# Gated short convolution and mLSTM layers over prompt and sample tokens

A Trainium2 kernel in Tile, and a series of changes to it. Each change is traced through the code, then its result is given.

`trunk` carries 576 token columns, 512 of the prompt and 64 of eight samples, through two layers, with the operands of the large matmuls split into high and low float32r parts whose products accumulate in PSUM. Intermediate tensors are staged in DRAM tiles such as `xcs`, `vps`, `vss` and `kss` and are fetched back for the recurrent layer, where `gate_rows` and `gate_columns` prepare the gates and `decay_scores` multiplies scores by masked exponentials. The sample tokens are handled in two halves `u` of 32 tokens, each token copied four times so that a half fills 128 partitions. VectorE, ScalarE and GpSimd share the elementwise work. Tile derives the semaphores from the tile accesses and reuses the slots of each tag, while `tc.issue_after` adds issue-order edges.

## The inputs

The reference program's inputs, by name, type and shape:

~~~text
x_prompt: float32 [1, 512, 1024]
x_sample: float32 [8, 8, 1024]
state_conv_a: float32 [1, 8, 2, 2048]
state_conv_b: float32 [1, 8, 3, 2048]
state_C: float32 [1, 8, 4, 512, 512]
state_n: float32 [1, 8, 4, 512]
state_m: float32 [1, 8, 4]
norm_w: float32 [2, 1024]
final_norm_w: float32 [1024]
a_w_in: float32 [1, 1024, 8192]
a_conv_w: float32 [1, 3, 2048]
a_w_out: float32 [1, 2048, 1024]
b_w_in: float32 [1, 1024, 4096]
b_conv_w: float32 [1, 4, 2048]
b_conv_b: float32 [1, 2048]
b_w_q: float32 [1, 2048, 2048]
b_w_k: float32 [1, 2048, 2048]
b_w_v: float32 [1, 2048, 2048]
b_w_if: float32 [1, 6144, 8]
b_b_if: float32 [1, 8]
b_skip: float32 [1, 2048]
b_onorm_w: float32 [1, 2048]
b_w_out: float32 [1, 2048, 1024]
~~~

## The kernel

This version passes the check below. Parts that the changes do not touch are left out, as marked.

~~~python
from collections import deque
from contextlib import ExitStack, nullcontext
import numpy as np
import concourse.bass as bass
from concourse import mybir
F32 = mybir.dt.float32
F32R = mybir.dt.float32r
BF16 = mybir.dt.bfloat16
AF = mybir.ActivationFunctionType
ALU = mybir.AluOpType
PSUM = bass.MemoryType.PSUM
DRAM = bass.MemoryType.DRAM
P = 128
D = 1024
W = 2048
KD = D // P
NW = W // P
NH = 4
NP = 512
NS = 64
NT = NP + NS
BIG = 2.0 ** 100
KSCALE = 512.0 ** -0.5
HALVES = ((0, 256, 256), (256, 576, 512))
COLS = {}
# ... lines 26 to 31 left out
NCOL = _n
CST = {}
# ... lines 34 to 38 left out
NCST = _n
N_SLOT = 70
HT = NT // 2
PACE = 3.45
NSQ = 4
# ... lines 44 to 46 left out
LAG = 6
AHEAD = 2
FH = 2
SECOND = tuple(range(2, 16))
FI = 1
EARLY = 3.45
NEARLY = 10
SLOTS = {}
WARM = 28
KEEP = 3
def trunk(tc, io):
    nc = tc.nc
    ctx = ExitStack()
    with ctx:
        act = ctx.enter_context(tc.tile_pool(name="act", bufs=N_SLOT))
        wpool = ctx.enter_context(tc.tile_pool(name="wpool", bufs=2))
        const = ctx.enter_context(tc.tile_pool(name="const", bufs=1))
        small = ctx.enter_context(tc.tile_pool(name="small", bufs=2))
        accs = [None, None]
        bank_tag = ["blk"]
        def accumulators(name, blocks=None):
# ... lines 68 to 71 left out
            for i in (0, 1) if blocks else (1,):
                stack = ctx.enter_context(ExitStack())
                accs[i] = stack, stack.enter_context(tc.tile_pool(name=f"{name}{i}", bufs=4, space=PSUM))
        loads = {}
        def load_buffers(tag, name, bufs=None):
            for t in ("C", "raw") if tag == "raw" else ("C",):
                if t in loads:
                    loads.pop(t)[0].close()
            stack = ctx.enter_context(ExitStack())
            loads[tag] = stack, stack.enter_context(tc.tile_pool(name=name, bufs=1)), bufs
        def load_tile(name, tag):
            uid[0] += 1
            return loads[tag][1].tile([P, 2, 512], F32, name=f"{name}{uid[0]}", tag=tag, bufs=loads[tag][2])
        dram = ctx.enter_context(tc.tile_pool(name="dram", bufs=1, space=DRAM))
        uid = [0]
        layer0 = [False]
        def X(n=NT, name="x"):
            uid[0] += 1
            if layer0[0]:
                return loads["C"][1].tile([P, n], F32, name=f"{name}{uid[0]}", tag="X", bufs=7)
            if name == "pu":
                return T(n, name=name)
            return loads["C"][1].tile([P, n], F32, name=f"{name}{uid[0]}", tag=name, bufs=3 if name == "ws" else 1)
        def T(n=NT, dt=F32, name="t"):
            uid[0] += 1
            SLOTS[f"{name}{uid[0]}"] = n
            return act.tile([P, n], dt, name=f"{name}{uid[0]}", tag="T")
        def R(n=NT, name="r"):
            return T(n, F32R, name)
        def mm(name="mm"):
            uid[0] += 1
            return accs[1][1].tile([P, 1024], F32, name=f"{name}{uid[0]}", tag="mm", bufs=2)
        def block(name="blk"):
            uid[0] += 1
            return accs[0][1].tile([P, 512], F32, name=f"{name}{uid[0]}", tag="blk", bufs=4)[:, 0:HT]
        def bank(name="b"):
            uid[0] += 1
            return accs[bank_tag[0] == "b1"][1].tile([P, 512], F32, name=f"{name}{uid[0]}", tag=bank_tag[0], bufs=4)
        def S(shape, dt=F32, name="s", bufs=2):
            uid[0] += 1
            return small.tile(shape, dt, name=f"{name}{uid[0]}", tag=name, bufs=bufs)
        def flat(acc, n=NT):
            return acc[:, 256:256 + n]
# ... lines 115 to 118 left out
        cols = const.tile([P, NCOL], F32, name="cols")
        cst = const.tile([P, NCST], F32, name="cst")
        g16 = const.tile([16, 42], F32, name="g16")
        def col(name, i=0):
            return cols[:, COLS[name] + i:COLS[name] + i + 1]
        def c(name, a=0, b=None):
            o, n = CST[name]
            return cst[:, o + a:o + (n if b is None else b)]
# ... lines 127 to 137 left out
        def later_load(**kw):
            with tc.issue_after(latest[0]):
                load(**kw)
        work = deque()
        def run(n=1):
            for _ in range(min(n, len(work))):
                work.popleft()()
        slow = deque()
        def drip():
            if slow:
                slow.popleft()()
# ... lines 149 to 158 left out
        def weight_tile():
            return load_tile("wr", "raw").rearrange("p a (k x) -> p (a k) x", x=P)
        def split_weights(raw, i, keep=False):
            if keep:
                hi, lo = [R(512, n).rearrange("p (k x) -> p k x", x=P) for n in ("kh", "kl")]
            else:
                uid[0] += 1
                hi = wpool.tile([P, 4, P], F32R, name=f"wh{uid[0]}", tag="hi", bufs=4)
                lo = wpool.tile([P, 4, P], F32R, name=f"wl{uid[0]}", tag="lo", bufs=4)
# ... lines 168 to 170 left out
        def raw_weights(chunk):
            raw = weight_tile()
            latest[0] = load(out=raw, in_=io["wts"][chunk]).ins
            return raw
        def weights(chunk, keep=False, raw=None):
            if raw is None:
                raw = raw_weights(chunk)
            return [split_weights(raw, i, keep) for i in range(2)]
        def step(acc, w, xs, k, first, last, parts=HALVES):
            hi, lo = w[k // 4]
            xh, xl = xs[k]
            for p, (a, x) in enumerate(((hi, xh), (hi, xl), (lo, xh))):
                for i, j, o in parts:
                    nc.tensor.matmul(acc[:, o:o + j - i], a[:, k % 4, :], x[:, i:j], start=(first and k == 0 and p == 0),
                                     stop=(last and k == 7 and p == 2))
# ... lines 186 to 196 left out
        def gemm(chunk0, nchunk, xs, pops=()):
            acc = mm("acc")
            for c_ in range(nchunk):
                products(acc, weights(chunk0 + c_), xs[8 * c_:8 * c_ + 8], c_ == 0, c_ == nchunk - 1, pops)
            return acc
        def parts_of(src):
            uid[0] += 1
            n = src.shape[1]
            hi, lo = [wpool.tile([P, n, P], F32R, name=f"w{t[0]}{uid[0]}", tag=t if n == 4 else t[0] + "x",
# ... lines 206 to 209 left out
        def mixed(xa, xb):
            a, b = T(name="fa"), T(name="fb")
            nc.vector.tensor_tensor(a[:, 0:HT], xa[:, 0:HT], xa[:, HT:NT], ALU.subtract)
            nc.vector.tensor_tensor(a[:, HT:NT], xb[:, HT:NT], a[:, 0:HT], ALU.add)
            nc.vector.tensor_tensor(b[:, 0:HT], xa[:, HT:NT], xb[:, HT:NT], ALU.subtract)
            nc.vector.tensor_tensor(b[:, HT:NT], xb[:, 0:HT], a[:, HT:NT], ALU.subtract)
            return split(a), split(b)
        def blocks_of(a, b, b11, xb):
            (ah, al), (bh, bl), (xh, xl) = a, b, xb
            f, g = slice(0, HT), slice(HT, NT)
            return {"t1": (ah[:, f], al[:, f]), "t2": (ah[:, g], al[:, g]), "t3": (bh[:, f], bl[:, f]),
                    "t4": (bh[:, g], bl[:, g]), "b11": b11, "b21": (xh[:, f], xl[:, f]), "b22": (xh[:, g], xl[:, g])}
        def forms(xa, xb):
            a, b = mixed(xa, xb)
            o = R(name="hl")
            nc.scalar.copy(o[:, 0:HT], xa[:, 0:HT])
            nc.vector.tensor_tensor(o[:, HT:NT], xa[:, 0:HT], o[:, 0:HT].bitcast(F32), ALU.subtract)
            return blocks_of(a, b, (o[:, 0:HT], o[:, HT:NT]), split(xb))
        ahead_of = {}
        def block_sums(r1, r2, n):
            a11, a12, a21, a22 = [r[:, i:n:2, :] for r in (r1, r2) for i in range(2)]
            s1, s2 = ([X(512, name="ws").rearrange("p (k x) -> p k x", x=P) for _ in range(2)] if n == 8 else
                      X(512, name="ws").rearrange("p (s k x) -> s p k x", s=2, x=P))
            nc.vector.tensor_tensor(s1, a21, a22, ALU.add)
            nc.vector.tensor_tensor(s2, s1, a11, ALU.add)
            return a11, a12, a21, a22, s1, s2
        def block_weights(c1, c2, six=False):
            if layer0[0]:
                r1, r2 = weight_tile(), weight_tile()
# ... lines 239 to 273 left out
            def add_up(out, block_):
                for g in groups:
                    tt(g[out], g[out], g[block_], ALU.add)
# ... lines 277 to 343 left out
        def mark(w, x):
            for b in [block("mark") for _ in range(4)]:
                nc.tensor.matmul(b, w, x, start=True, stop=True)
# ... lines 347 to 359 left out
        def gemm_pair(c1, c2, fs, xs, out1, out2, mid=None, then=None, pops=0):
            if (c1, c2) not in ahead_of:
                block_weights(c1, c2)
            block_pair(c1, c2, fs, xs, out1, out2, False, mid, then, pops)
# ... lines 364 to 372 left out
        def sumsq(ssq, x, first, eng=nc.vector):
            if first:
                nc.scalar.activation(ssq, x, AF.Square)
            else:
                q = T(name="sq")
                nc.scalar.activation(q, x, AF.Square)
                eng.tensor_tensor(ssq, ssq, q, ALU.add)
        last_diag, last_sum = [], []
        def rms_columns(ssq, b, fast=False):
            n = ssq[0].shape[1] // b
            sums = bank("sums")[0:b, 0:n]
# ... lines 384 to 412 left out
            def first():
                nc.scalar.activation(cv, u, AF.Copy, scale=taps[h])
                nc.vector.tensor_copy(ext[:, :, h:h + 8], u[:, NP:NT].rearrange("p (b t) -> p b t", t=8))
            def tap(s):
                nc.vector.scalar_tensor_tensor(cv[:, s:NP], u[:, 0:NP - s], taps[h - s], cv[:, s:NP],
                                               ALU.mult, ALU.add)
                nc.vector.scalar_tensor_tensor(cs, ext[:, :, h - s:h - s + 8], taps[h - s], cs, ALU.mult, ALU.add)
            return [first] + [lambda s=s: tap(s) for s in range(1, n)]
        def conv(*args):
            for go in conv_steps(*args):
                go()
        load(out=cols, in_=io["cols"])
        half_ = const.tile([P, 8], F32, name="half")
        nc.gpsimd.memset(half_, -0.5)
        warm = const.tile([P, 256], BF16, name="warm")
        nc.vector.memset(warm, 0.0)
        def warm_up(n):
            b = bank("warm")
            for _ in range(n):
                ins = nc.tensor.matmul(b[:, 0:256], warm[:, 0:128], warm, start=True, stop=True).ins
            return ins
# ... lines 434 to 466 left out
        def raw_product(acc, w=None):
            if w is not None:
                products(acc, w, h1, True, True)
            raws.append(T(name="raw"))
            return nc.scalar.copy(raws[-1], flat(acc)).ins
        fs = []
        def first_blocks(j):
            for x, i in ((xs[2 * j], 2 * j), (xs[2 * j + 1], 2 * j + 1)):
                nc.vector.tensor_scalar(x, x, col("norm0", i), None, ALU.mult)
            b11 = [x[:, 0:HT] for x in h1[2 * j]]
            fs.append(blocks_of(*mixed(xs[2 * j], xs[2 * j + 1]), b11, h1[2 * j + 1]))
# ... lines 478 to 492 left out
        cpa = const.tile([P, NW, 2], F32, name="cpa")
# ... lines 494 to 502 left out
            def gated(u=u, c_=cx[0], x=cx[1]):
                nc.vector.tensor_tensor(c_, c_, rb2, ALU.mult)
                nc.vector.tensor_tensor(u, x, c_, ALU.mult)
            def saved(u=u, cv=cv, f=f):
                nc.gpsimd.tensor_copy(cpa[:, f, :], u[:, NP - 2:NP])
                nc.vector.tensor_tensor(cv, cv, rb, ALU.mult)
# ... lines 509 to 531 left out
            def product(i):
                if f == 0:
                    return raws[i]
                acc = mm("acc")
                products(acc, weights(4 * f + i, raw=zb[i - 2]), h1, True, True)
                return flat(acc)
# ... lines 538 to 554 left out
        x1s = dram.tile([KD, P, NT], F32, name="x1s")
        ssq = T(name="ssq")
        h2 = []
        for m in range(KD):
            acc = gemm(64 + 2 * m, 2, ya)
            x = T(name="x")
            load(out=x, in_=io["xT"][m])
            nc.vector.tensor_tensor(x, flat(acc), x, ALU.add)
            store(out=x1s[m], in_=x)
            h2.append(split(x, col("norm1", m)))
            sumsq(ssq, x, m == 0)
        cpb = const.tile([P, NW, 3], F32, name="cpb")
        xcs = dram.tile([NW, P, NT], F32, name="xcs")
# ... lines 568 to 578 left out
        for f in range(NW):
            if f % 4 == 0:
                ext = T(352, name="ext")
                load(out=ext, in_=io["exb"][f // 4])
            ext_f = ext[:, 88 * (f % 4):88 * (f % 4) + 88].rearrange("p (b t) -> p b t", t=11)
            if f < 2:
# ... lines 585 to 600 left out
            def begin(f=f, u=u, ext_f=ext_f, cv=cv):
                cv.append(T(name="xc"))
                cv.extend(conv_steps(cv[0], u, ext_f, [col(f"cb{j}", f) for j in range(4)]))
                cv[1]()
            def end(f=f, u=u, ext=ext, cv=cv):
                nc.gpsimd.tensor_copy(cpb[:, f, :], u[:, NP - 3:NP])
                nc.scalar.activation(cv[0], cv[0], AF.Silu, bias=col("cbias", f))
                store_act(out=xcs[f], in_=cv[0])
                if f % 4 == 3:
                    store(out=io["exb_out"][f // 4], in_=ext)
                if f == NW - 1:
                    store(out=io["cpb_out"], in_=cpb)
            slow.extend([begin] + [lambda s=s, cv=cv: cv[s]() for s in (2, 3, 4)] + [end])
            if f >= LAG:
# ... lines 615 to 619 left out
        def gates(group, tiles):
            w = S([P, P], name="wif")
            later_load(out=w, in_=io["wif"][group])
            for a, b, _ in HALVES:
                g = bank("g")
                for j in range(4):
                    nc.tensor.matmul(g[32 * j:32 * j + 32, 0:b - a], w[:, 32 * j:32 * j + 32], tiles[j][:, a:b],
                                     start=True, stop=True)
                if (a, group) == (0, 0) or (b, group) == (NT, 0):
                    nc.vector.tensor_copy(gacc[:, a:b], g[:, 0:b - a])
                else:
                    nc.vector.tensor_tensor(gacc[:, a:b], g[:, 0:b - a], gacc[:, a:b], ALU.add)
        def spread(t, dup, copy=nc.gpsimd.tensor_copy):
            for u in range(2):
                copy(dup[:, 128 * u:128 * u + 128].rearrange("p (s x) -> p s x", s=4),
                     t[:, NP + 32 * u:NP + 32 * u + 32].unsqueeze(1).broadcast_to([P, 4, 32]))
        def by_token(t, scale, prompt, sample):
            pa, pb = bank("ta"), bank("tb")
            for it in range(4):
                nc.tensor.transpose(pa[:, 128 * it:128 * it + 128], t[:, 128 * it:128 * it + 128], ident)
            nc.tensor.transpose(pb[0:NS, 0:128], t[:, NP:NT], ident)
            ta, tb = T(512, name="ta"), T(128, name="tb")[0:NS, :]
            nc.scalar.activation(ta, pa, AF.Copy, scale=scale)
            nc.vector.tensor_scalar(tb, pb[0:NS, 0:128], scale, None, ALU.mult)
            store_act(out=prompt, in_=ta.rearrange("p (i d) -> p i d", d=128))
            store(out=sample, in_=tb)
        def copies(t, u):
            return t[32 * u:32 * u + 32, :].unsqueeze(0).broadcast_to([4, 32, 512])
        vps = [dram.tile([P, 4, 512], F32, name=f"vps{h}") for h in range(NH)]
        kps = [dram.tile([4, P, 512], F32, name=f"kps{h}") for h in range(NH)]
        vss = [dram.tile([NS, 512], F32, name=f"vss{h}") for h in range(NH)]
        kss = [dram.tile([NS, 512], F32, name=f"kss{h}") for h in range(NH)]
        xc, fc = [], []
        accumulators("acc1")
        bank_tag[0] = "b1"
        mark(xm[0][0][:, 0:P], xm[0][0][:, 0:HT])
        def later_tile(f):
            x = T(name="x")
            later_load(out=x, in_=xcs[f])
            return x
        def mixed_load(j):
            xa, xb = later_tile(2 * j), later_tile(2 * j + 1)
            return lambda: fc.append(forms(xa, xb))
        def mixed_blocks(j):
            mixed_load(j)()
        def tokens(h, dt, v):
            s = slice(128 * dt, 128 * dt + 128)
            work.append(lambda: by_token(v, 1.0, vps[h][:, :, s], vss[h][:, s]))
        for h in range(NH):
            vt = []
            for dt in (0, 2):
                f = 4 * h + dt
                pair = [T(name="v") for _ in range(2)]
                gemm_pair(96 + 2 * f, 98 + 2 * f, fm, xm, *pair, mid=[lambda j=j: mixed_blocks(j) for j in range(4)] if f == NW - 2 else None,
                          then=(100 + 2 * f, 102 + 2 * f) if f < NW - 2 else (176, 178))
                for i, v in enumerate(pair):
                    vt.append(v)
                    tokens(h, dt + i, v)
# ... lines 678 to 682 left out
        FAR = (3, 0, 1)
        far = {h: [dram.tile([P, 512], F32, name=f"far{h}{i}") for i in range(3)] for h in FAR}
        nst = const.tile([P, NH, 2, 4, 4], F32, name="nst")
        def query_norm(st, dt, q):
            if dt == 0:
                st["qn"] = S([P, P], name="qn", bufs=3)
                nc.gpsimd.memset(st["qn"], 0.0)
            t = S([P, 64], name="qm")
            v = [a.rearrange("p (u g t) -> p u g t", u=2, t=8) for a in (q[:, NP:NT], t)]
            o = st["qn"].rearrange("p (g x) -> p g x", x=32)
            nc.gpsimd.tensor_tensor(v[1], v[0], nst[:, st["h"], :, dt, :].unsqueeze(3).broadcast_to([P, 2, 4, 8]), ALU.mult)
            for u in range(2):
                d = o[:, :, 8 * u:8 * u + 8]
                if dt:
                    nc.gpsimd.tensor_tensor(d, d, v[1][:, u], ALU.add)
                else:
                    nc.gpsimd.tensor_copy(d, v[1][:, u])
        later_load(out=nst.rearrange("p h u d g -> p (h u d g)"), in_=io["nst"])
        def unit(h, u, dt):
            uid[0] += 1
            halves = []
            for i in range(2):
                t = load_tile("c", "C")
                later_load(out=t, in_=io["cs"][(h * 2 + u) * 4 + dt][:, 2 * i:2 * i + 2])
                halves.append(t)
            return halves
# ... lines 709 to 752 left out
        def second_norm(ms):
            for m in ms:
                nc.vector.scalar_tensor_tensor(xs[m], xs[m], col("norm1", m), rb, ALU.mult, ALU.mult)
                h2.append(split(xs[m]))
# ... lines 757 to 759 left out
        def meet(h, i):
            query_state(heads[h], waiting.pop(), i)
            n = met.index((h, i)) + 1
            if n < len(met):
                waiting.append(unit(met[n][0], *divmod(met[n][1], 4)))
        heads = [dict(h=h, kt=[], qt=[], kd=[], qp=[]) for h in range(NH)]
        order = [4 * h + dt for h in (3, 0, 1, 2) for dt in range(4)]
        for h in (3, 0, 1, 2):
            st = heads[h]
            for dt in range(4):
# ... lines 770 to 793 left out
                if dt % 2 == 0:
                    qpt = T(512, name="qp")
                    nc.gpsimd.memset(qpt, 0.0)
                    st["qp"].append(qpt.rearrange("p (d x) -> p d x", d=2))
                query_norm(st, dt, q)
                for u in range(2):
                    nc.gpsimd.tensor_copy(
                        st["qp"][-1][:, dt % 2, 128 * u:128 * u + 128].rearrange("p (g x) -> p g x", x=32)[:, :, 8 * u:8 * u + 8],
                        q[:, NP + 32 * u:NP + 32 * u + 32].rearrange("p (g t) -> p g t", t=8))
# ... lines 803 to 810 left out
            if h in (3, 0, 1):
                slow.extend(lambda h=h, i=i: meet(h, i) for i in range(8))
        accumulators("acc2", False)
        load_buffers("raw", "raw2", 2)
        load_buffers("C", "states2", 6)
# ... lines 816 to 826 left out
        def silu(out, src):
            with tc.issue_after(table[0]):
                last_silu[:] = [nc.scalar.activation(out, src, AF.Silu).ins]
        def silu_table():
            with tc.issue_after(last_exp[0].ins):
                table.append(nc.scalar.preload_act_table_set("silu_and_others").ins)
            raw_z.extend(t for h in range(NH) for t in zs[h])
        keep = T(name="keep")
        load(out=keep[0:16, :], in_=io["keep"])
        G = {}
        def bt(ap):
            return ap.rearrange("p (b t) -> p b t", t=8)
        def gt(ap):
            return ap.rearrange("p (g t) -> p g t", t=8)
        rows = [T(name=n)[0:16, :] for n in ("ig", "fg", "t1", "lf")]
        rows += [T(512, name="bun"), T(384, name="bs"), T(256, name="sm")[0:16, :]]
        for t in rows:
            nc.gpsimd.memset(t, 0.0)
        nc.gpsimd.memset(rows[5][32:48, 0:128], 1.0)
        Rs, Rp, pick = R(name="Rs"), R(128, name="Rp"), const.tile([48, 16], F32R, name="pick")
        for t in (Rs, Rp, pick):
            nc.scalar.activation(t[0:48, :], cst[0:48, 0:t.shape[1]], AF.Copy, scale=0.0)
        for i in (0, 32):
            nc.scalar.copy(pick[i:i + 16, :], ident[i:i + 16, i:i + 16])
        def gate_rows():
            ig, fg, t1, lf, bun, bs, sm = rows
            Rh, Rl, bh, bl = Rs[0:16, :], Rs[32:48, :], Rp[0:16, :], Rp[32:48, :]
            B, M, Rr = fg, t1, lf
            for a, b, _ in HALVES:
                g = bank("gs")
                nc.tensor.matmul(g[0:64, 0:b - a], c("sel"), gacc[:, a:b], start=True, stop=True)
                nc.vector.tensor_scalar(fg[:, a:b], g[32:48, 0:b - a], g16[:, 1:2], None, ALU.add)
                nc.vector.tensor_scalar(ig[:, a:b], g[0:16, 0:b - a], g16[:, 0:1], None, ALU.add)
            nc.vector.scalar_tensor_tensor(t1, fg, -1.0, fg, ALU.mult, ALU.max)
            nc.scalar.activation(t1, t1, AF.Exp, scale=-1.0)
            nc.vector.tensor_scalar(lf, t1, 1.0, None, ALU.add)
            nc.vector.scalar_tensor_tensor(t1, lf, 1.0, t1, ALU.subtract, ALU.subtract)
            nc.scalar.activation(lf, lf, AF.Ln)
            nc.vector.tensor_tensor(t1, lf, t1, ALU.subtract)
            nc.vector.scalar_tensor_tensor(lf, fg, 0.0, t1, ALU.min, ALU.subtract)
            nc.vector.tensor_tensor_scan(B, keep[0:16, :], lf, 0.0, ALU.mult, ALU.add)
            nc.vector.tensor_tensor_scan(M[:, 0:NP], lf[:, 0:NP], ig[:, 0:NP], 0.0, ALU.add, ALU.max)
            for b in range(8):
                s = slice(NP + 8 * b, NP + 8 * b + 8)
                nc.vector.tensor_tensor_scan(M[:, s], lf[:, s], ig[:, s], g16[:, 2 + b:3 + b], ALU.add, ALU.max)
            store(out=io["m_out"], in_=M)
            nc.vector.tensor_tensor(Rr, B, M, ALU.subtract)
            nc.vector.tensor_copy(Rh, Rr)
            nc.vector.tensor_tensor(Rl, Rr, Rh.bitcast(F32), ALU.subtract)
            nc.vector.tensor_tensor(bun[0:16, :], ig[:, 0:NP], B[:, 0:NP], ALU.subtract)
            nc.scalar.activation(bun[32:48, :], M[:, 0:NP], AF.Exp, scale=-1.0)
            nc.scalar.activation(bun[64:80, :], bun[0:16, :], AF.Exp, bias=Rr[:, NP - 1:NP])
            s_a, s_wl, s_wi, s_t = [sm[:, 64 * i:64 * i + 64] for i in range(4)]
            nc.vector.tensor_tensor(s_a, ig[:, NP:NT], B[:, NP:NT], ALU.subtract)
            nc.vector.tensor_tensor(bt(s_wl), bt(s_a), bt(Rr[:, NP:NT])[:, :, 7:8].broadcast_to([16, 8, 8]), ALU.add)
            nc.vector.tensor_tensor(bt(s_wi), bt(Rr[:, NP:NT]), g16[:, 2:10].unsqueeze(2).broadcast_to([16, 8, 8]), ALU.add)
            nc.scalar.activation(sm[:, 64:192], sm[:, 64:192], AF.Exp)
            nc.scalar.activation(s_t, M[:, NP:NT], AF.Exp, scale=-1.0)
            for u in range(2):
                tok = slice(32 * u, 32 * u + 32)
                def perm(row):
                    return bs[row:row + 16, 0:128].rearrange("p (g x) -> p g x", x=32)[:, :, 8 * u:8 * u + 8]
                def dupd(row):
                    return bs[row:row + 16, 128 + 128 * u:256 + 128 * u].rearrange("p (s x) -> p s x", s=4)
                nc.vector.tensor_copy(perm(0), gt(Rr[:, NP + 32 * u:NP + 32 * u + 32]))
                for t, r in ((bh, Rh), (bl, Rl)):
                    nc.vector.tensor_copy(t[:, 0:128].rearrange("p (g x) -> p g x", x=32)[:, :, 8 * u:8 * u + 8],
                                          gt(r[:, NP + 32 * u:NP + 32 * u + 32].bitcast(F32)))
                nc.gpsimd.tensor_copy(dupd(0), s_a[:, tok].unsqueeze(1).broadcast_to([16, 4, 32]))
                nc.vector.tensor_copy(perm(32), gt(s_t[:, tok]))
                nc.vector.tensor_copy(perm(64), gt(s_wi[:, tok]))
                nc.gpsimd.tensor_copy(dupd(32), s_wl[:, tok].unsqueeze(1).broadcast_to([16, 4, 32]))
            dw = S([16, 4, 8], name="dw", bufs=1)
            nc.vector.tensor_tensor(dw, g16[:, 10:42].rearrange("p (h b) -> p h b", b=8),
                                    bt(s_wi)[:, :, 7].unsqueeze(1).broadcast_to([16, 4, 8]), ALU.mult)
            G.update(bun=bun, bs=bs, dw=dw)
        def gate_columns():
            pc = bank("pc")
            for i in range(4):
                nc.tensor.transpose(pc[:, 80 * i:80 * i + 80], G["bun"][0:80, 128 * i:128 * i + 128], ident[0:80, 0:80])
            colp = S([P, 320], name="colp", bufs=1)
            nc.vector.tensor_copy(colp, pc[:, 0:320])
            pc = bank("pc")
            for i in range(3):
                nc.tensor.transpose(pc[:, 80 * i:80 * i + 80], G["bs"][0:80, 128 * i:128 * i + 128], ident[0:80, 0:80])
            nc.tensor.matmul(pc[:, 240:272], c("ones")[0:16, :], G["dw"].rearrange("p h b -> p (h b)"),
                             start=True, stop=True)
            cols_ = S([P, 272], name="cols", bufs=1)
            nc.vector.tensor_copy(cols_, pc[:, 0:272])
            G.update(p=colp.rearrange("p (i r) -> p i r", r=80), cols=colp, s=cols_[:, 0:240].rearrange("p (i r) -> p i r", r=80),
                     dec=cols_[:, 240:272])
        masks = R(512, name="masks")
        nc.scalar.copy(masks[:, 0:128], ident)
        nc.scalar.copy(masks[:, 128:256], c("causal"))
        nc.scalar.copy(masks[:, 256:512], c("smask"))
        last_exp = []
        def decay_scores(h, t):
            eye = masks[:, 0:128]
            def onehot(r):
                return pick[:, r:r + 1].broadcast_to([48, P])
            blocks = ((0, 0, 512, 0), (1, 0, 384, 1), (1, 384, 512, 3), (2, 0, 256, 2))
            d, e = bank("d"), T(512, name="e")
            for _, a, b, jt in [x for x in blocks if x[0] == t]:
                nc.tensor.matmul(d[:, a:a + 128], eye, masks[:, 128:256], start=True, stop=False)
                nc.tensor.matmul(d[:, a:a + 128], onehot(4 * h + jt), Rs[0:48, 128 * jt:128 * jt + 128], start=False, stop=True)
                if jt < 3:
                    nc.tensor.matmul(d[:, a + 128:b], onehot(4 * h + jt), Rs[0:48, 128 * jt + 128:NP], start=True, stop=True)
                last_exp[:] = [nc.scalar.activation(e[:, a:b], d[:, a:b], AF.Exp, bias=G["p"][:, jt, 4 * h + jt:4 * h + jt + 1])]
            if t == 2:
                for u in range(2):
                    s = slice(256 + 128 * u, 384 + 128 * u)
                    nc.tensor.matmul(d[:, s], eye, masks[:, s], start=True, stop=False)
                    nc.tensor.matmul(d[:, s], onehot(4 * h), Rp[0:48, :], start=False, stop=True)
                    last_exp[:] = [nc.scalar.activation(e[:, s], d[:, s], AF.Exp, bias=G["s"][:, 1 + u, 4 * h:4 * h + 1])]
            if h not in Sc:
                Sc[h] = fetched.pop(("S", h))
            nc.vector.tensor_tensor(Sc[h][t], Sc[h][t], e, ALU.mult)
        seln = const.tile([P, 4], F32R, name="seln")
        with tc.issue_after(last_q):
            nc.scalar.copy(seln, c("seln"))
        def stack(src, scale, lows, out):
            hi = R(512, "sth")[:, 0:src.shape[1]]
            if scale is not None:
                nc.scalar.activation(src, src, AF.Copy, scale=scale)
            nc.scalar.copy(hi, src)
            nc.vector.scalar_tensor_tensor(out, hi.bitcast(F32), lows, src, ALU.mult, ALU.add)
        fetched = {}
        def fetch(name, *srcs, n=512):
            fetched[name] = []
            for src in srcs:
                t = T(n, name="ld")
                load(out=t, in_=src)
                fetched[name].append(t)
        def fetch_values(h):
            fetch(("v", h), *[vps[h][:, jt, :] for jt in range(4)])
        def fetch_stack(h):
            fetch(("vs", h), *[copies(vss[h], u) for u in range(2)])
        def value_stack(h):
            st = heads[h]
            st["vst"] = []
            for raw in fetched.pop(("vs", h)):
                o = R(514, "vst")
                stack(raw, None, c("v_low"), o[:, 0:512])
                nc.scalar.copy(o[:, 512:514], c("v_one"))
                st["vst"].append(o)
        def key_stack(h, u):
            st = heads[h]
            raw, = fetched.pop(("ks", h, u))
            o = R(512, "kst")
            stack(raw, G["s"][:, 1 + u, 32 + 4 * h:33 + 4 * h], c("k_low"), o)
# ... lines 977 to 979 left out
            t = S([P, 4, 4], name="ns")
            nc.gpsimd.tensor_tensor(t, nst[:, h, u], G["dec"][:, 8 * h + 4 * u:8 * h + 4 * u + 4].unsqueeze(1)
                                    .broadcast_to([P, 4, 4]), ALU.mult)
            nc.vector.tensor_tensor(nst[:, h, u], pn[:, 0:16].rearrange("p (d g) -> p d g", g=4), t, ALU.add)
            st[u] = [R(512, "km") for _ in range(4)]
            for g, t in enumerate(st[u]):
                nc.scalar.activation(t, o.bitcast(F32), AF.Copy, scale=c("gmask", g, g + 1))
        ORDER = (2, 0, 1, 3)
# ... lines 988 to 990 left out
        def load_half(n):
            if n < 2 * len(units):
                h, u, dt = units[n // 2]
                i = n % 2
                uid[0] += 1
                t = load_tile("c", "C")
                later_load(out=t, in_=io["cs"][(h * 2 + u) * 4 + dt][:, 2 * i:2 * i + 2])
                halves[n] = t
        def store_half(after=None):
            while behind:
                n, t = behind.pop(0)
                h, u, dt = units[n // 2]
                ins = store(out=io["cs_out"][(h * 2 + u) * 4 + dt][:, 2 * (n % 2):2 * (n % 2) + 2], in_=t).ins
                if after is not None:
                    tc.add_manual_dep(ins, after.name, mybir.DependencyInfo(mybir.DependencyClass.NoSync,
                                                                            mybir.DependencyReason.DATA))
        def piece(n):
            h, u, dt = units[n // 2]
            i = n % 2
            st = heads[h]
            if i == 0:
                if "vst" not in st:
                    value_stack(h)
                if u not in st:
                    key_stack(h, u)
                m = n // 8 + 1
                j = (ORDER[m // 2], m % 2) if m < 8 else None
                if dt == 0 and j:
                    fetch(("ks", *j), copies(kss[j[0]], j[1]))
                    if j[1] == 0 and "vst" not in heads[j[0]] and ("vs", j[0]) not in fetched:
                        fetch_stack(j[0])
                if dt == 3 and j:
                    key_stack(*j)
                if h == 2:
                    query_state(st, [halves[n], halves[n + 1]], 4 * u + dt)
            load_half(n + 2)
            kst, vst, dec, ct = st[u], st["vst"][u], G["dec"], halves.pop(n)
            o = 8 * h + 4 * u + 2 * i
            for j in range(2):
                r = bank("r")
                nc.tensor.matmul(r, kst[2 * i + j][:, 128 * dt:128 * dt + 128], vst[:, 0:512], start=True, stop=True)
# ... lines 1032 to 1039 left out
        def finish(h):
            while any(x[0] == h for x in stream):
                stream.popleft()[1]()
        def prep_values(h, jt):
            t = fetched[("v", h)][jt]
            a, b = R(514, "vh"), R(512, "vl")
            nc.scalar.copy(a[:, 0:512], t)
# ... lines 1047 to 1057 left out
        def preps(h):
            work.extend(lambda jt=jt: prep_values(h, jt) for jt in range(4))
            work.extend(lambda t=t: prep_scores(h, t) for t in range(4))
            work.append(lambda: "vst" in heads[h] or value_stack(h))
        def weighted_keys(h, dt):
# ... lines 1063 to 1068 left out
            heads[h][("kw", dt)] = hi, lo
        def wide(acc, w3, vs, first, last):
            (wh, wl), (vh, vl) = w3, vs
            for p, (w, b) in enumerate(((wh, vh), (wl, vh), (wh, vl))):
                n = 258 if p < 2 else 256
                ends = dict(start=(first and p == 0), stop=(last and p == 2))
                nc.tensor.matmul(acc[:, 256:512], w, b[:, 0:256], **ends)
                nc.tensor.matmul(acc[:, 512:512 + n], w, b[:, 256:256 + n], skip_group_check=True, **ends)
        def numerators(h, it):
            st = heads[h]
            nums = st.setdefault("nums", [])
            acc = mm("num")
            for jt in range(it + 1):
                t, o = ((0, 0), (1, 0), (2, 0), (1, 384))[jt]
                o += 128 * (it - jt)
                wide(acc, [x[:, o:o + 128] for x in st["p"][t]], st["v"][jt], jt == 0, jt == it)
                tick(0.7)
            t = T(514, name="num")
# ... lines 1087 to 1101 left out
        def head_norm(h):
# ... lines 1103 to 1117 left out
            nc.vector.tensor_scalar(vv, vv, 1e-5, None, ALU.add)
            nc.gpsimd.tensor_tensor(sc, vv, half_[:, 0:5], ALU.pow)
            nc.vector.tensor_tensor(sc, sc, rq, ALU.mult)
            nc.vector.scalar_tensor_tensor(tt, mv[:, :, 0], -1.0, sc, ALU.mult, ALU.mult)
# ... lines 1122 to 1154 left out
        def split_out(f):
            y2[f] = split(y2[f])
        def final_state(h, dt):
            st = heads[h]
            acc = mm("cp")
            for jt in range(4):
                wide(acc, [x[:, 128 * jt:128 * jt + 128] for x in st[("kw", dt)]], st["v"][jt], jt == 0, jt == 3)
                tick(0.7)
            t = T(514, name="cp")
            nc.scalar.copy(t, flat(acc, 514))
            store_act(out=io["cp_out"][4 * h + dt], in_=t)
        def fetch_keys(h, dt):
            fetch(("k", h, dt), kps[h][dt])
        x2 = []
        def fetch_x(m):
            fetch(("x1", m), x1s[m], n=NT)
        def first_half(m, pops=()):
            if m + 1 < KD:
                fetch_x(m + 1)
            x, = fetched.pop(("x1", m))
            acc = mm("acc")
            products(acc, weights(208 + 2 * m), y2[0:8], True, True, pops)
            nc.vector.tensor_tensor(x, flat(acc), x, ALU.add)
            x2.append(x)
        with tc.issue_after(last_q):
            nc.scalar.preload_act_table_set("natural_log_exp_and_others")
        run(len(work))
        if 0 in far:
            fetch(("S", 0), *far[0])
        fetch_values(0)
        fetch_stack(0)
        fetch_stack(2)
        fetch(("ks", 2, 0), copies(kss[2], 0))
        load_half(0)
        load_half(1)
        gate_rows()
        st = heads[2]
        work.extend(lambda dt=dt: scores(st, dt) for dt in range(4))
        work.extend(lambda u=u: sample_scores(st, u) for u in range(2))
        z_tile((2, 5))
        z_tile((1, 3, 5, 7))
        value_stack(0)
        value_stack(2)
        work.append(gate_columns)
        z_tile((4,))
        clock[:] = EARLY, EARLY
        for jt in range(4):
            prep_values(0, jt)
        for dt in range(2):
            fetch_keys(0, dt)
        def decays(h):
            work.extend(lambda t=t: decay_scores(h, t) for t in range(3))
        decays(0)
        z_tile((1, 3, 5))
        if 1 in far:
            fetch(("S", 1), *far[1])
        decays(1)
        work.extend(lambda t=t: prep_scores(0, t) for t in range(4))
        z_tile((0, 1, 2, 3, 4, 5, 6))
        for h in range(NH):
# ... lines 1215 to 1223 left out
            if h == 0:
                fetch(("S", 3), *far[3])
            if h in (0, 3):
                sample_numerators(h)
                head_norm(h)
            if h < 3 and "vst" not in heads[h + 1] and ("vs", h + 1) not in fetched:
                fetch_stack(h + 1)
            if h == 0:
# ... lines 1232 to 1242 left out
            for f in range(4 * h, 4 * h + 4):
                fetch(("x", f), xcs[f], n=NT)
            if h == 3:
                break
# ... lines 1247 to 1299 left out
        def columns(i):
            spread[i] = rms_columns([ssq[:, cuts[i]], sq[i]], (80, 128)[i], True)
            return last_sum[0]
        def row(i):
            spread[i] = rms_spread(spread[i])
            return last_sum[0]
        def final(i):
            if i == 0:
                for m in range(KD):
                    x = x2[m][:, cuts[0]]
                    nc.vector.scalar_tensor_tensor(x, x, col("fin", m), spread[0], ALU.mult, ALU.mult)
                    store(out=io["yT"][m][:, cuts[0]], in_=x)
                return
            for m, k in ((0, 2), (2, 2), (4, 2), (6, 1), (7, 1)):
                y = T(512, name="y")[:, 0:256 * k].rearrange("p (k t) -> p k t", t=256)
                for j in range(k):
                    nc.vector.scalar_tensor_tensor(y[:, j, :], x2[m + j][:, cuts[1]], col("fin", m + j), spread[1],
                                                   ALU.mult, ALU.mult)
                store(out=io["yT"][m:m + k, :, cuts[1]].rearrange("k p t -> p k t"), in_=y)
        wk = []
        def ahead(m):
            while len(wk) < min(m + AHEAD, KD):
                wk.append(weights(209 + 2 * len(wk), keep=len(wk) >= KD - KEEP))
            return wk[m]
        for m in range(KD):
            second_half(m, ahead(m), (0, 1) if m < KD - KEEP else (0,))
            if m == 4:
                finish(3)
        store(out=io["n_out"], in_=nst.rearrange("p h u d g -> p (h u d g)"))
        for i in range(KEEP):
            with tc.issue_after(last_sum[0]) if i else nullcontext():
                second_half(KD - KEEP + i, wk[KD - KEEP + i], (1,), hook={0: (H0, lambda: columns(0)), 1: (H1, lambda: row(0))}.get(i))
            if i == 1:
                final(0)
        columns(1)
        with tc.issue_after(last_sum[0]):
            warm_up(WARM2)
        row(1)
        final(1)
def _consts():
    p = np.arange(P)
    cst = np.zeros((P, NCST), np.float32)
    def put(name, a):
        o, n = CST[name]
        cst[:, o:o + n] = a
    put("ident", np.eye(P))
    put("ones", 1.0)
    put("causal", np.where(p[None, :] >= p[:, None], 0.0, -BIG))
    s, g, t = p // 32, (p // 8) % 4, p % 8
    q = np.arange(P)
    m = np.empty((P, 2, P))
    for u in range(2):
        ok = (q[None, :] // 32 == g[:, None]) & ((q[None, :] // 8) % 4 == u) & (q[None, :] % 8 >= t[:, None])
        m[:, u] = np.where(ok, 0.0, -BIG)
    put("smask", m.reshape(P, 256))
    r = np.arange(16) // 4
    sel = np.zeros((P, 64), np.float32)
    sel[:, 0:16] = p[:, None] % 32 == r[None, :]
    sel[:, 32:48] = p[:, None] % 32 == 4 + r[None, :]
    put("sel", sel)
    put("seln", ((g[:, None] == np.arange(4)[None, :]) & (s[:, None] % 2 == 0)).astype(np.float32))
# ... lines 1361 to 1371 left out
def _chunks(w):
    k, m = w.shape
    return w.reshape(k // D, KD, P, m // P, P).transpose(3, 0, 2, 1, 4)
# ... lines 1375 to 1386 left out
    def put(name, v):
        v = v.reshape(-1, P).T
        cols[:, COLS[name]:COLS[name] + v.shape[1]] = v
# ... lines 1390 to 1400 left out
    def ext(st):
        n = st.shape[1]
        e = np.zeros((4, P, 4, 8, 8 + n), np.float32)
        e[..., :n] = st.reshape(8, n, 4, 4, P).transpose(2, 4, 3, 0, 1)
        return e.reshape(4, P, -1)
# ... lines 1406 to 1422 left out
_OUTS = {
# ... lines 1424 to 1426 left out
def _results(r):
# ... lines 1428 to 1430 left out
    C = r["cs_out"].reshape(4, 2, 4, P, 4, 512).transpose(1, 4, 0, 2, 3, 5).reshape(8, NH, 512, 512)
# ... lines 1432 to 1442 left out
def kernel(**inputs):
# ... lines 1444 to 1449 left out
    for n, a in arrays.items():
        args[n] = nc.dram_tensor(n, a.shape, mybir.dt.from_np(a.dtype), kind="ExternalInput").ap()
    for n, s in _OUTS.items():
        args[n] = nc.dram_tensor(n, s, F32, kind="ExternalOutput").ap()
# ... lines 1454 to 1458 left out
~~~

## The check

Each version is built for the chip and then run in the instruction-level simulator with its race detector on. The run must end, and the outputs must be finite and agree with the reference within bounds. A version can fail by a data race (a PSUM bank conflict among them), a semaphore race, a deadlock, NaN or inf, wrong values, a read of memory that it has not written, or a refusal by the build. The simulator fills memory that was never written with NaN and refuses most reads of bytes that still belong to an earlier tile. Tile gives a tile its slot at its first write; tiles of one tag take their slots in the order in which the code first writes them, while other ready work may be reordered; a deadlock over slots is found when the kernel is built.

## Change 1, to the kernel above

~~~diff
--- before.py
+++ after.py
@@ -926,17 +926,23 @@
                 return pick[:, r:r + 1].broadcast_to([48, P])
             blocks = ((0, 0, 512, 0), (1, 0, 384, 1), (1, 384, 512, 3), (2, 0, 256, 2))
             d, e = bank("d"), T(512, name="e")
-            for _, a, b, jt in [x for x in blocks if x[0] == t]:
-                nc.tensor.matmul(d[:, a:a + 128], eye, masks[:, 128:256], start=True, stop=False)
-                nc.tensor.matmul(d[:, a:a + 128], onehot(4 * h + jt), Rs[0:48, 128 * jt:128 * jt + 128], start=False, stop=True)
-                if jt < 3:
-                    nc.tensor.matmul(d[:, a + 128:b], onehot(4 * h + jt), Rs[0:48, 128 * jt + 128:NP], start=True, stop=True)
+            mine = [x for x in blocks if x[0] == t]
+            for i, (_, a, b, jt) in enumerate(mine):
+                nc.tensor.matmul(d[:, a:a + 128], eye, masks[:, 128:256], start=(i == 0), stop=False, skip_group_check=True)
+            if t == 2:
+                nc.tensor.matmul(d[:, 256:512], eye, masks[:, 256:512], start=False, stop=False, skip_group_check=True)
+            for _, a, b, jt in mine:
+                nc.tensor.matmul(d[:, a:b], onehot(4 * h + jt), Rs[0:48, 128 * jt:128 * jt + b - a], start=False,
+                                 stop=(a, t) != (0, 2), skip_group_check=True)
+            if t == 2:
+                for u in range(2):
+                    nc.tensor.matmul(d[:, 256 + 128 * u:384 + 128 * u], onehot(4 * h), Rp[0:48, :], start=False, stop=(u == 1),
+                                     skip_group_check=True)
+            for _, a, b, jt in mine:
                 last_exp[:] = [nc.scalar.activation(e[:, a:b], d[:, a:b], AF.Exp, bias=G["p"][:, jt, 4 * h + jt:4 * h + jt + 1])]
             if t == 2:
                 for u in range(2):
                     s = slice(256 + 128 * u, 384 + 128 * u)
-                    nc.tensor.matmul(d[:, s], eye, masks[:, s], start=True, stop=False)
-                    nc.tensor.matmul(d[:, s], onehot(4 * h), Rp[0:48, :], start=False, stop=True)
                     last_exp[:] = [nc.scalar.activation(e[:, s], d[:, s], AF.Exp, bias=G["s"][:, 1 + u, 4 * h:4 * h + 1])]
             if h not in Sc:
                 Sc[h] = fetched.pop(("S", h))
~~~

The change regroups the matmuls of `decay_scores` so that each bank `d` gets one `start=True`, masks first, then the `onehot` products in single wider matmuls, then all the exponentials. Two things are to be checked: whether columns of `d` outside the first mask block have clear written-bits at their first matmul, and whether each `Rs` and `Rp` product lands on the columns that its exponential reads.

`d = bank("d")` is a `[P, 512]` F32 tile of 2,048 bytes per partition, which is one PSUM bank. The first mask matmul covers 128 partitions with `start=(i == 0)`. By the Trainium skill's PSUM page, a starting matmul clears the written-bits of its whole bank, so every column outside `d[:, 0:128]` is clear afterwards. At t = 1 the second mask overwrites 384:512, and at t = 2 `masks[:, 256:512]` overwrites 256:512. Tile keeps two TensorE instructions on one bank of a tensor in queue order, so the matmuls into `d` keep this order and the starting one comes first. No later matmul into `d` starts again, so each product adds on mask columns and overwrites the others.

The `Rs` slice has `b - a` columns from `128 * jt`: 0:512 for jt = 0, 128:512 for jt = 1, 256:512 for jt = 2 and 384:512 for jt = 3. Its first 128 columns meet the causal mask. `Rp` lands on 256:384 and 384:512, over the two `smask` halves.

The exponentials read 0:512 at t = 0, 0:384 and 384:512 at t = 1, and 0:256, 256:384 and 384:512 at t = 2. Each range is complete, and Tile orders its read behind the matmuls.

Verdict: it passes the check.

Result: the version passed the check.

## Change 2, to the kernel above

~~~diff
--- before.py
+++ after.py
@@ -631,8 +631,8 @@
                     nc.vector.tensor_tensor(gacc[:, a:b], g[:, 0:b - a], gacc[:, a:b], ALU.add)
         def spread(t, dup, copy=nc.gpsimd.tensor_copy):
             for u in range(2):
-                copy(dup[:, 128 * u:128 * u + 128].rearrange("p (s x) -> p s x", s=4),
-                     t[:, NP + 32 * u:NP + 32 * u + 32].unsqueeze(1).broadcast_to([P, 4, 32]))
+                copy(dup[:, 128 * u:128 * u + 128].rearrange("p (x s) -> p x s", s=4),
+                     t[:, NP + 32 * u:NP + 32 * u + 32].unsqueeze(2).broadcast_to([P, 32, 4]))
         def by_token(t, scale, prompt, sample):
             pa, pb = bank("ta"), bank("tb")
             for it in range(4):
@@ -644,7 +644,7 @@
             store_act(out=prompt, in_=ta.rearrange("p (i d) -> p i d", d=128))
             store(out=sample, in_=tb)
         def copies(t, u):
-            return t[32 * u:32 * u + 32, :].unsqueeze(0).broadcast_to([4, 32, 512])
+            return t[32 * u:32 * u + 32, :].unsqueeze(1).broadcast_to([32, 4, 512])
         vps = [dram.tile([P, 4, 512], F32, name=f"vps{h}") for h in range(NH)]
         kps = [dram.tile([4, P, 512], F32, name=f"kps{h}") for h in range(NH)]
         vss = [dram.tile([NS, 512], F32, name=f"vss{h}") for h in range(NH)]
@@ -887,15 +887,15 @@
                 def perm(row):
                     return bs[row:row + 16, 0:128].rearrange("p (g x) -> p g x", x=32)[:, :, 8 * u:8 * u + 8]
                 def dupd(row):
-                    return bs[row:row + 16, 128 + 128 * u:256 + 128 * u].rearrange("p (s x) -> p s x", s=4)
+                    return bs[row:row + 16, 128 + 128 * u:256 + 128 * u].rearrange("p (x s) -> p x s", s=4)
                 nc.vector.tensor_copy(perm(0), gt(Rr[:, NP + 32 * u:NP + 32 * u + 32]))
                 for t, r in ((bh, Rh), (bl, Rl)):
                     nc.vector.tensor_copy(t[:, 0:128].rearrange("p (g x) -> p g x", x=32)[:, :, 8 * u:8 * u + 8],
                                           gt(r[:, NP + 32 * u:NP + 32 * u + 32].bitcast(F32)))
-                nc.gpsimd.tensor_copy(dupd(0), s_a[:, tok].unsqueeze(1).broadcast_to([16, 4, 32]))
+                nc.gpsimd.tensor_copy(dupd(0), s_a[:, tok].unsqueeze(2).broadcast_to([16, 32, 4]))
                 nc.vector.tensor_copy(perm(32), gt(s_t[:, tok]))
                 nc.vector.tensor_copy(perm(64), gt(s_wi[:, tok]))
-                nc.gpsimd.tensor_copy(dupd(32), s_wl[:, tok].unsqueeze(1).broadcast_to([16, 4, 32]))
+                nc.gpsimd.tensor_copy(dupd(32), s_wl[:, tok].unsqueeze(2).broadcast_to([16, 32, 4]))
             dw = S([16, 4, 8], name="dw", bufs=1)
             nc.vector.tensor_tensor(dw, g16[:, 10:42].rearrange("p (h b) -> p h b", b=8),
                                     bt(s_wi)[:, :, 7].unsqueeze(1).broadcast_to([16, 4, 8]), ALU.mult)
@@ -1345,7 +1345,7 @@
     put("ident", np.eye(P))
     put("ones", 1.0)
     put("causal", np.where(p[None, :] >= p[:, None], 0.0, -BIG))
-    s, g, t = p // 32, (p // 8) % 4, p % 8
+    g, s, t = p // 32, p % 4, (p // 4) % 8
     q = np.arange(P)
     m = np.empty((P, 2, P))
     for u in range(2):
~~~

The change reorders the four copies of each sample token from copy-major to token-major in `spread`, `copies`, `dupd` and the indices of `_consts`. Two things are to be checked: whether all four sites give partition `p` the same token and copy, and whether the query-side columns written by `perm` and `query_norm` still match the columns of `smask` under the new row order.

`spread` fills column 4x + s of each 128-column half of `dup` from token 32u + x, and `dupd` does the same in `bs`. The transposes in `gate_columns` turn those columns into the partitions of `G["s"][:, 1 + u, :]`. `copies` yields rows in the order x, s, so row 4x + s of an `ld` tile is token 32u + x. In `_consts`, p = 4x + s gives `p % 4` = s, `p // 32` = x // 8 and `(p // 4) % 8` = x % 8, the copy, sequence and step. Partition 37 is token 9, copy 1, sequence 1, step 1 at all four sites.

On the query side, `perm` sends token 32u + 8g + t to column 32g + 8u + t, and `query_norm` writes `o[:, :, 8 * u:8 * u + 8]` in the same layout. `smask` decodes its columns with `q // 32`, `(q // 8) % 4` and `q % 8`, which return g, u and t. The diff touches none of these, and row order does not enter them.

Masks, biases, keys and values are thus permuted alike, and sums over the 128 rows pair the same terms.

Verdict: it passes the check.

Result: the version passed the check.

## Change 3, to the kernel above

~~~diff
--- before.py
+++ after.py
@@ -644,7 +644,7 @@
             store_act(out=prompt, in_=ta.rearrange("p (i d) -> p i d", d=128))
             store(out=sample, in_=tb)
         def copies(t, u):
-            return t[32 * u:32 * u + 32, :].unsqueeze(0).broadcast_to([4, 32, 512])
+            return t[32 * u:32 * u + 32, :].unsqueeze(1).broadcast_to([32, 4, 512])
         vps = [dram.tile([P, 4, 512], F32, name=f"vps{h}") for h in range(NH)]
         kps = [dram.tile([4, P, 512], F32, name=f"kps{h}") for h in range(NH)]
         vss = [dram.tile([NS, 512], F32, name=f"vss{h}") for h in range(NH)]
~~~

The change makes `copies` return its broadcast view as 32 tokens by 4 copies instead of 4 copies by 32 tokens. Two things are to be checked: whether the rows loaded from `vss` and `kss` keep the order that `spread`, `dupd` and the constants use, and whether the `[32, 4, 512]` view fills all 128 partitions of each `ld` tile.

`copies(vss[h], u)` and `copies(kss[j[0]], j[1])` are the sources that `fetch` loads, so row p of those tiles now holds token p // 4. `dupd` still writes `"p (s x) -> p s x"`; after the transposes of `gate_columns`, partition p of `G["s"][:, 1 + u, :]` belongs to token p % 32. `_consts` still has `s, g, t = p // 32, (p // 8) % 4, p % 8`. Take partition 8. The fetched key row is token 2, step 2 of sequence 0. `key_stack` scales it by `G["s"][:, 1 + u, 32 + 4 * h:33 + 4 * h]`, the weight of token 8, and row 8 of `seln` selects column 1, sequence 1. In `decay_scores` the mask and the bias of row 8 are token 8's as well, while row 8 of the value stack is token 2's.

The view has 32 × 4 = 128 rows of 512, as many as the `ld` tile, so every partition is written and the data stay finite.

The sample states and outputs are therefore built from keys and values under the weights and masks of other tokens. The prompt path does not go through `copies`.

Verdict: it gives wrong values.

Result: the version gave wrong values.

~~~text
output 0 (1, 512, 1024): relative error 1.578e-06 (under 2e-2 is asked for); farthest at (0, 427, 135): 1.5425798892974854 for 1.5425716638565063
output 1 (8, 8, 1024): relative error 4.341e-01 (under 2e-2 is asked for); farthest at (6, 7, 8): 1.7091783285140991 for -0.6802336573600769
output 2 (1, 1, 2, 2048): relative error 7.976e-07 (under 2e-2 is asked for); farthest at (0, 0, 1, 1514): -1.966763973236084 for -1.9667688608169556
output 3 (1, 8, 2, 2048): relative error 8.117e-07 (under 2e-2 is asked for); farthest at (0, 0, 1, 256): -6.265687465667725 for -6.265695571899414
output 4 (1, 1, 3, 2048): relative error 7.784e-07 (under 2e-2 is asked for); farthest at (0, 0, 0, 490): 1.418565273284912 for 1.418562412261963
[cut]
~~~

## Change 4, on top of change 2

~~~diff
--- before.py
+++ after.py
@@ -935,8 +935,6 @@
             if t == 2:
                 for u in range(2):
                     s = slice(256 + 128 * u, 384 + 128 * u)
-                    nc.tensor.matmul(d[:, s], eye, masks[:, s], start=True, stop=False)
-                    nc.tensor.matmul(d[:, s], onehot(4 * h), Rp[0:48, :], start=False, stop=True)
                     last_exp[:] = [nc.scalar.activation(e[:, s], d[:, s], AF.Exp, bias=G["s"][:, 1 + u, 4 * h:4 * h + 1])]
             if h not in Sc:
                 Sc[h] = fetched.pop(("S", h))
@@ -951,7 +949,7 @@
             nc.scalar.copy(hi, src)
             nc.vector.scalar_tensor_tensor(out, hi.bitcast(F32), lows, src, ALU.mult, ALU.add)
         fetched = {}
-        def fetch(name, *srcs, n=512):
+        def fetch(name, *srcs, n=512, load=load):
             fetched[name] = []
             for src in srcs:
                 t = T(n, name="ld")
@@ -960,7 +958,7 @@
         def fetch_values(h):
             fetch(("v", h), *[vps[h][:, jt, :] for jt in range(4)])
         def fetch_stack(h):
-            fetch(("vs", h), *[copies(vss[h], u) for u in range(2)])
+            fetch(("vs", h), *[copies(vss[h], u) for u in range(2)], load=add_load)
         def value_stack(h):
             st = heads[h]
             st["vst"] = []
@@ -1016,7 +1014,7 @@
                 m = n // 8 + 1
                 j = (ORDER[m // 2], m % 2) if m < 8 else None
                 if dt == 0 and j:
-                    fetch(("ks", *j), copies(kss[j[0]], j[1]))
+                    fetch(("ks", *j), copies(kss[j[0]], j[1]), load=add_load)
                     if j[1] == 0 and "vst" not in heads[j[0]] and ("vs", j[0]) not in fetched:
                         fetch_stack(j[0])
                 if dt == 3 and j:
@@ -1184,7 +1182,7 @@
         fetch_values(0)
         fetch_stack(0)
         fetch_stack(2)
-        fetch(("ks", 2, 0), copies(kss[2], 0))
+        fetch(("ks", 2, 0), copies(kss[2], 0), load=add_load)
         load_half(0)
         load_half(1)
         gate_rows()
~~~

The change removes the mask and `Rp` matmuls before the sample exponentials in `decay_scores`, and loads the value and key stacks through `add_load`. Two things are to be checked: whether `d[:, 256:512]` holds mask plus `Rp` product when the `t == 2` exponentials read it, and whether `add_load` fills each `ld` tile with the same rows, ordered after the `vss` and `kss` writes.

At `t == 2` the list comprehension keeps one block, `(2, 0, 256, 2)`. Its matmuls write `d[:, 0:128]` twice and `d[:, 128:256]` once, since `jt < 3`. The removed pair was the writer of `d[:, s]` for s = 256:384 and 384:512. The two remaining exponentials still read `d[:, s]`, 256 columns or 1,024 bytes per partition that this `d` never writes.

`bank` gives every tile one of four slots under `bank_tag[0]`, and `piece` takes `r = bank("r")` from the same function and writes all 512 columns. When `d` takes over such a slot, its upper half still belongs to the earlier tile. The starting matmul does not help: the Trainium skill's PSUM page says that it clears written-bits and leaves the data. The simulator refuses the read at the `t == 2` activation. A chip would exponentiate the old tile's numbers, without mask or `Rp`.

For the stacks, `fetch` makes the same call with `out=t, in_=src`, so tile and source view are unchanged, and the read of `d` does not depend on them.

Verdict: it reads memory that it has not written, or goes out of bounds.

Result: the version read memory that it had not written, or went out of bounds.

~~~text
RuntimeError: Attempt to read data for psum tensor d2239_15869 (id: 355) accessed memory that's potentially conflicting with
  - r2237_15856 (line 109, 
~~~
